# A change to a kernel

A Trainium2 kernel in Tile. Each change is traced through the code before it is run; then its result is given, and at the end why.

## The inputs

From the reference program:

~~~python
D_MODEL = 1024
BATCH = 1
SEQ = 512
DEPTH = 2
ROPE_BASE = 10000.0
NORM_EPS = 1e-6
MLA_HEADS = D_MODEL // 128
MLA_QK_NOPE = 128
MLA_QK_ROPE = 64
MLA_V_DIM = 128
MLA_Q_LORA = 3 * D_MODEL // 8
MLA_KV_LORA = D_MODEL // 8
ATTN_Q_BLOCK = 128
POOL_WINDOWS = (2, 4, 8, 16)
POOL_GROUPS = len(POOL_WINDOWS)
POOL_GROUP_DIM = D_MODEL // POOL_GROUPS
MIX_A = MLA_HEADS * MLA_V_DIM
MIX_B = POOL_GROUPS * POOL_GROUP_DIM
EVEN_MIX = MIX_A + MIX_B
EVEN_SPLITS = (MLA_Q_LORA, MLA_Q_LORA + MLA_KV_LORA, MLA_Q_LORA + MLA_KV_LORA + MLA_QK_ROPE,
               MLA_Q_LORA + MLA_KV_LORA + MLA_QK_ROPE + MIX_B)
EVEN_IN = EVEN_SPLITS[-1] + EVEN_MIX
RET_HEADS = D_MODEL // 256
RET_DK = 256
RET_DV = 512
RET_CHUNK = 128
RET_QK = RET_HEADS * RET_DK
RET_V = RET_HEADS * RET_DV
ODD_IN = 2 * RET_QK + 2 * RET_V
N_EVEN = (DEPTH + 1) // 2
N_ODD = DEPTH // 2
kernel_name = 'hybrid_mla_pool_retention_encoder'
_drawn_inputs = setup_inputs
def setup_inputs(seed: int = 0) -> dict:
    key = jax.random.key(seed)
    ks = jax.random.split(key, 24)
    f32 = jnp.float32
    nrm = lambda k, shape, scale: jax.random.normal(k, shape, f32) * scale
    gain = lambda k, shape: 1.0 + 0.05 * jax.random.normal(k, shape, f32)
    x = jax.random.normal(ks[0], (BATCH, SEQ, D_MODEL), f32)
    positions = (jnp.arange(SEQ, dtype=jnp.int32)[None, :]
                 + jax.random.randint(ks[1], (BATCH, 1), 0, 4096, dtype=jnp.int32))
    base_decay = jnp.log(2.0 ** (5.0 + jnp.arange(RET_HEADS, dtype=f32)) - 1.0)
    return {
        'x': x,
        'positions': positions,
        'a_norm_g': gain(ks[2], (N_EVEN, D_MODEL)),
        'a_w_in': nrm(ks[3], (N_EVEN, D_MODEL, EVEN_IN), D_MODEL ** -0.5),
        'a_q_norm_g': gain(ks[4], (N_EVEN, MLA_Q_LORA)),
        'a_w_uq': nrm(ks[5], (N_EVEN, MLA_Q_LORA, MLA_HEADS * (MLA_QK_NOPE + MLA_QK_ROPE)), MLA_Q_LORA ** -0.5),
        'a_kv_norm_g': gain(ks[6], (N_EVEN, MLA_KV_LORA)),
        'a_w_ukv': nrm(ks[7], (N_EVEN, MLA_KV_LORA, MLA_HEADS * (MLA_QK_NOPE + MLA_V_DIM)), MLA_KV_LORA ** -0.5),
        'a_pool_w': nrm(ks[8], (N_EVEN, POOL_GROUPS, POOL_GROUP_DIM, POOL_GROUP_DIM), POOL_GROUP_DIM ** -0.5),
        'a_pool_scale': 1.0 + 0.1 * jax.random.normal(ks[9], (N_EVEN, MIX_B), f32),
        'a_w_out': nrm(ks[10], (N_EVEN, EVEN_MIX, D_MODEL), EVEN_MIX ** -0.5),
        'r_norm_g': gain(ks[11], (N_ODD, D_MODEL)),
        'r_w_in': nrm(ks[12], (N_ODD, D_MODEL, ODD_IN), D_MODEL ** -0.5),
        'r_decay_fwd': base_decay[None, :] + 0.1 * jax.random.normal(ks[13], (N_ODD, RET_HEADS), f32),
        'r_decay_bwd': base_decay[None, :] + 0.1 * jax.random.normal(ks[14], (N_ODD, RET_HEADS), f32),
        'r_gn_g': gain(ks[15], (N_ODD, RET_V)),
        'r_w_out': nrm(ks[16], (N_ODD, RET_V, D_MODEL), RET_V ** -0.5),
        'final_norm_g': gain(ks[17], (D_MODEL,)),
    }
def setup_inputs(seed=0):
    import zlib
    import numpy as np
    out = dict(_drawn_inputs(seed))
    spreads = {}
    factors = {'a_q_norm_g': 8.0,
     'a_kv_norm_g': 8.0,
     'a_pool_scale': 5.135,
     'r_norm_g': 3.182,
     'r_gn_g': 6.355}
    for name, (base, spread) in spreads.items():
        noise = np.random.default_rng([zlib.crc32(name.encode()), seed]).standard_normal(out[name].shape)
        drawn = base * np.exp(spread * noise) if base else spread * noise
        out[name] = __import__('jax').numpy.asarray(drawn.astype(out[name].dtype))
    for name, factor in factors.items():
        out[name] = (out[name] * factor).astype(out[name].dtype)
    return out
~~~

## The kernel

This version passes the check below.

~~~python
import math
from contextlib import ExitStack
import numpy as np
import concourse.bass as bass
import concourse.tile as tile
from concourse import mybir
from concourse._compat import with_exitstack
from concourse.masks import make_identity
F32 = mybir.dt.float32
F32R = mybir.dt.float32r
I32 = mybir.dt.int32
I16 = mybir.dt.int16
AF = mybir.ActivationFunctionType
ALU = mybir.AluOpType
AX = mybir.AxisListType
P = 128
T = 512
DM = 1024
EPS = 1e-6
TWO_PI = 2.0 * math.pi
INV_2PI = 1.0 / TWO_PI
PIECES = (6.28125, 0.0019378662109375, -2.562999725341797e-06, 3.968374073792802e-09)
RND = 12582912.0
PI_LO = 3.1415925
WINDOWS = (2, 4, 8, 16)
PAD = 16
AN, QN, KVN, PSC, RN, GN = 0, 8, 11, 12, 20, 28
NVEC = 44
@with_exitstack
def trunk(ctx: ExitStack, tc: tile.TileContext, x, positions, a_norm_g, a_w_in, a_q_norm_g, a_w_uq,
          a_kv_norm_g, a_w_ukv, a_pool_w, a_pool_scale, a_w_out, r_norm_g, r_w_in, r_decay_fwd,
          r_decay_bwd, r_gn_g, r_w_out, final_norm_g, freqs, edges, x_turned, vectors, out):
    nc = tc.nc
    sb = ctx.enter_context(tc.tile_pool(name="sb", bufs=1))
    ps = ctx.enter_context(tc.tile_pool(name="ps", bufs=1, space=bass.MemoryType.PSUM))
    count = [0]
    BUFS = {"hT": 16, "xT": 8, "y": 8, "V": 8, "qk": 8, "pt": 8, "t": 9, "l1": 13,
            "raw": 4, "wH": 4, "wL": 3, "tw": 2, "x2": 2, "sm": 24}
    PBUFS = {"mm": 4, "sc": 2, "tr": 2}
    def S(tag, shape=(P, T), dt=F32):
        count[0] += 1
        return sb.tile(list(shape), dt, tag=tag, name=f"{tag}_{count[0]}", bufs=BUFS[tag])
    def C(name, shape, dt=F32):
        return sb.tile(list(shape), dt, tag=name, name=name, bufs=1)
    def PS(tag):
        count[0] += 1
        return ps.tile([P, T], F32, tag=tag, name=f"{tag}_{count[0]}", bufs=PBUFS[tag])
    mm = nc.tensor.matmul
    act = nc.scalar.activation
    V = nc.vector
    G = nc.gpsimd
    pin = tc.keep_in_program_order
    def f(ap):
        return ap.bitcast(F32)
    def mm3(pt, lH, lL, rH, rL, st, sp, pin=False):
        i = mm(pt, lhsT=lH, rhs=rH, start=st, stop=False)
        if pin:
            tc.keep_in_program_order(i)
        mm(pt, lhsT=lH, rhs=rL, start=False, stop=False)
        mm(pt, lhsT=lL, rhs=rH, start=False, stop=sp)
    cuts = [None, None]
    def split(src, tag):
        h = S(tag, dt=F32R)
        l = S(tag, dt=F32R)
        cuts[:] = nc.scalar.copy(h, src), V.tensor_sub(l, src, f(h))
        return h, l
    def wunit(src, *dims):
        return wsplit(*wload(src, *dims))
    def wload(src, *dims):
        n = int(np.prod(dims))
        names = "abc"[:len(dims)]
        pat = f"p ({' '.join(names)}) -> p {' '.join(names)}"
        kw = dict(zip(names, dims))
        raw = S("raw", (P, 1024))
        rv = raw[:, :n].rearrange(pat, **kw) if len(dims) > 1 else raw[:, :n]
        if isinstance(src, list):
            for i, one in enumerate(src):
                nc.sync.dma_start(rv[:, :, i], one)
        else:
            nc.sync.dma_start(rv, src)
        return raw, n, pat, kw, len(dims)
    def wsplit(raw, n, pat, kw, nd, cuts=1, then=lambda i: i):
        h = S("wH", (P, 1024), F32R)
        l = S("wL", (P, 1024), F32R)
        for i in range(cuts):
            c = slice(i * n // cuts, (i + 1) * n // cuts)
            then(nc.scalar.copy(h[:, c], raw[:, c]))
            then(V.tensor_sub(l[:, c], raw[:, c], f(h[:, c])))
        if nd > 1:
            return h[:, :n].rearrange(pat, **kw), l[:, :n].rearrange(pat, **kw)
        return h[:, :n], l[:, :n]
    mhalf = C("mhalf", (P, 8))[:, 0:4]
    cols = C("cols", (P, 48))[:, 0:NVEC]
    fq = C("fq", (P, 8))[:, 0:4]
    edge = C("edge", (P, 64))
    dec = C("dec", (P, 8))
    ssq = C("ssq", (P, 16))
    lg = C("lg", (P, 8))
    nlb = C("nlb", (P, 8))
    fsum = C("fsum", (P, 16))
    r2, nr2, r2s = [C(n, (P, 8))[:, 0:4] for n in ("r2", "nr2", "r2s")]
    C("fill", (P, 16))
    w_in = a_w_in[0]
    G.memset(mhalf, -0.5)
    nc.scalar.dma_start(cols, vectors)
    pin(nc.scalar.copy(fsum[:, 0:4], mhalf))
    xT = [S("xT") for _ in range(8)]
    xt = []
    def w_cols(w, c0):
        return wunit(w[:, c0:c0 + P].rearrange("(k p) n -> p k n", p=P), 8, P)
    raws = []
    def load_pair(q):
        raw = S("raw", (P, 1024))
        for i in range(2):
            k = 2 * q + i
            nc.sync.dma_start(xT[k], x_turned[k])
            nc.sync.dma_start(raw[:, i * 384:(i + 1) * 384], w_in[k * P:(k + 1) * P, 0:384])
        raws.append(raw)
    for q in range(3):
        load_pair(q)
    zero = S("t", dt=F32R)
    G.memset(f(zero), 0.0)
    warm = PS("sc")
    for i in range(8):
        mm(warm, lhsT=zero[:, 0:P], rhs=zero, start=True, stop=True)
    ident = C("ident", (P, P))
    make_identity(nc, ident)
    ones = C("ones", (P, P), F32R)
    G.memset(f(ones), 1.0)
    def col(i):
        return cols[:, i:i + 1]
    def pow_mhalf(sums, scale):
        v = S("sm", (P, 4))
        V.tensor_scalar(out=v, in0=sums, scalar1=scale, scalar2=EPS, op0=ALU.mult, op1=ALU.add)
        r = S("sm", (P, 4))
        G.tensor_tensor(out=r, in0=v, in1=mhalf, op=ALU.pow)
        return r
    def token_sums(sq):
        h, l = split(sq, "t")
        pt = PS("tr")
        tc.keep_in_program_order(mm(pt, lhsT=ones, rhs=h, start=True, stop=False))
        mm(pt, lhsT=ones, rhs=l, start=False, stop=True)
        sums = S("sm", (P, 4))
        junk = S("t")
        for t in range(4):
            tk = slice(t * P, (t + 1) * P)
            V.scalar_tensor_tensor(out=junk[:, tk], in0=pt[:, tk], scalar=1.0, in1=ident, op0=ALU.mult,
                                   op1=ALU.mult, accum_out=sums[:, t:t + 1])
        return sums
    def bcast(r, scale=1.0):
        if scale != 1.0:
            rs = S("sm", (P, 4))
            V.tensor_scalar(out=rs, in0=r, scalar1=scale, scalar2=1.0, op0=ALU.mult, op1=ALU.mult)
            r = rs
        rh = S("sm", (P, 4), F32R)
        V.tensor_copy(rh, r)
        rl = S("sm", (P, 4))
        V.tensor_sub(rl, r, f(rh))
        dh = S("t", dt=F32R)
        dl = S("t", dt=F32R)
        for t in range(4):
            tk = slice(t * P, (t + 1) * P)
            V.tensor_scalar(out=dh[:, tk], in0=ident, scalar1=f(rh)[:, t:t + 1], scalar2=1.0,
                            op0=ALU.mult, op1=ALU.mult)
            act(dl[:, tk], ident, AF.Copy, scale=rl[:, t:t + 1])
        pt = PS("tr")
        tc.keep_in_program_order(mm(pt, lhsT=ones, rhs=dh, start=True, stop=False))
        mm(pt, lhsT=ones, rhs=dl, start=False, stop=True)
        return pt
    later = []
    def tick(n):
        for _ in range(min(n, len(later))):
            later.pop(0)()
    def tables(ci, sgn, tag, work):
        r, k, kh, c, s = S(work), S(work), S(work), S(tag), S(tag)
        def ts(out, a, s1, s2, o0, o1):
            later.append(lambda: V.tensor_scalar(out=out, in0=a, scalar1=s1, scalar2=s2, op0=o0, op1=o1))
        def stt(out, a, sc, b, o1=ALU.add):
            later.append(lambda: V.scalar_tensor_tensor(out=out, in0=a, scalar=sc, in1=b, op0=ALU.mult, op1=o1))
        later.append(lambda: pin(V.tensor_scalar(out=r, in0=posf, scalar1=fq[:, ci:ci + 1], scalar2=1.0,
                                                 op0=ALU.mult, op1=ALU.mult)))
        ts(k, r, INV_2PI, RND, ALU.mult, ALU.add)
        ts(k, k, RND, 1.0, ALU.subtract, ALU.mult)
        ts(kh, k, 1.0 / 4096.0, RND, ALU.mult, ALU.add)
        ts(kh, kh, RND, 4096.0, ALU.subtract, ALU.mult)
        stt(k, kh, -1.0, k)
        for part in (kh, k):
            for pc in PIECES[:3]:
                stt(r, part, -pc, r)
        stt(k, kh, 1.0, k)
        stt(r, k, -PIECES[3], r)
        ts(k, r, INV_2PI, RND, ALU.mult, ALU.add)
        ts(k, k, RND, 1.0, ALU.subtract, ALU.mult)
        for pc in PIECES:
            stt(r, k, -pc, r)
        ts(r, r, PI_LO, -PI_LO, ALU.min, ALU.max)
        later.append(lambda: act(s, r, AF.Sin, scale=sgn))
        stt(k, r, -1.0, r, ALU.min)
        later.append(lambda: act(c, k, AF.Sin, bias=fq[:, 3:4]))
        return c, s
    hH, hL = [], []
    held = [PS("mm") for _ in range(3)]
    def x_pair(q):
        wh = S("wH", (P, 1024), F32R)
        wl = S("wL", (P, 1024), F32R)
        for i in range(2):
            k = 2 * q + i
            h = S("hT", dt=F32R)
            l = S("hT", dt=F32R)
            pin(act(h, xT[k], AF.Copy, scale=col(AN + k)))
            c = slice(i * 384, (i + 1) * 384)
            pin(nc.scalar.copy(wh[:, c], raws[q][:, c]))
            pin(V.scalar_tensor_tensor(out=l, in0=xT[k], scalar=col(AN + k), in1=f(h), op0=ALU.mult,
                                       op1=ALU.subtract))
            pin(V.tensor_sub(wl[:, c], raws[q][:, c], f(wh[:, c])))
            hH.append(h)
            hL.append(l)
        return [w[:, :768].rearrange("p (k n) -> p k n", k=2) for w in (wh, wl)]
    us = [x_pair(0)]
    load_pair(3)
    nc.sync.dma_start(fq, freqs)
    posf = S("x2")
    posi = S("V", dt=I32)
    nc.sync.dma_start(posi, positions[0].partition_broadcast(P))
    kv_raw = wload(w_in[:, 384:512].rearrange("(k p) n -> p k n", p=P), 8, P)
    for i in range(8):
        v = S("l1")
        nc.sync.dma_start(v, x[0, i // 2 * P:(i // 2 + 1) * P, i % 2 * T:(i % 2 + 1) * T])
        xt.append(v)
    for q in range(4):
        if q < 3:
            us.append(x_pair(q + 1))
        uH, uL = us[q]
        for k in (2 * q, 2 * q + 1):
            for m in range(3):
                ms = slice(m * P, (m + 1) * P)
                mm3(held[m], uH[:, k % 2, ms], uL[:, k % 2, ms], hH[k], hL[k], k == 0, k == 7)
    pin(V.tensor_copy(posf, posi))
    nc.sync.dma_start(edge, edges.partition_broadcast(P))
    nc.sync.dma_start(dec[:, 0:4], r_decay_fwd[0].partition_broadcast(P))
    nc.sync.dma_start(dec[:, 4:8], r_decay_bwd[0].partition_broadcast(P))
    def gemm_T(w, c0, nm, evac, hH, hL, first=None):
        for m in range(nm):
            uH, uL = wsplit(*first) if first else w_cols(w, c0 + m * P)
            pt = PS("mm")
            for k in range(8):
                mm3(pt, uH[:, k], uL[:, k], hH[k], hL[k], k == 0, k == 7)
            evac(m, pt)
            tick(2)
    cq = []
    def keep_R(m, pt):
        c = S("y")
        V.tensor_mul(c, pt, R)
        cq.append(c)
    for i in range(8):
        act(S("t"), xt[i], AF.Square, accum_out=ssq[:, i:i + 1])
    ss = S("sm", (P, 4))
    V.tensor_reduce(out=ss, in_=ssq[:, 0:8].rearrange("p (t q) -> p t q", q=2), axis=AX.X, op=ALU.add)
    R = C("R", (P, T))
    rp = bcast(pow_mhalf(ss, 1.0 / DM))
    nc.scalar.copy(R, rp)
    for m in range(3):
        keep_R(m, held[m])
    gemm_T(w_in, 384, 1, keep_R, hH, hL, kv_raw)
    raw = S("raw", (P, 1024))
    r3 = raw[:, 0:512].rearrange("p (k n) -> p k n", k=8)
    nc.sync.dma_start(r3, w_in[:, 512:576].rearrange("(k p) n -> p k n", p=P))
    u = S("wH", (P, 1024), F32R)
    u3 = u.rearrange("p (k n) -> p k n", k=8)
    nc.scalar.copy(u3[:, :, 0:64], r3)
    V.tensor_sub(u3[:, :, 64:128], r3, f(u3[:, :, 0:64]))
    krp = PS("sc")
    for k in range(8):
        mm(krp, lhsT=u3[:, k], rhs=hH[k], start=k == 0, stop=False)
        mm(krp, lhsT=u3[:, k], rhs=hL[k], start=False, stop=k == 7)
    def rope_rows(pt, c, s):
        raw = S("t")
        sw = S("t")
        t1 = S("t")
        nc.scalar.copy(raw, pt)
        for b in range(4):
            o = b ^ 1
            nc.sync.dma_start(sw[b * 32:(b + 1) * 32], raw[o * 32:(o + 1) * 32])
        V.tensor_mul(t1, raw, c)
        V.tensor_mul(sw, sw, s)
        V.tensor_add(t1, t1, sw)
        return t1
    kr = S("y")
    low = S("t")
    nc.scalar.copy(low[0:64], krp[64:128])
    V.tensor_add(low[0:64], krp[0:64], low[0:64])
    V.tensor_mul(kr[0:64], low[0:64], R[0:64])
    nc.scalar.copy(kr[64:128], kr[0:64])
    def norm_T(cs, n, gcol, scale):
        sq = S("t")
        act(sq, cs[0], AF.Square)
        for c in cs[1:]:
            s2 = S("t")
            act(s2, c, AF.Square)
            V.tensor_add(sq, sq, s2)
        yield
        r = pow_mhalf(token_sums(sq), 1.0 / n)
        yield
        rb = bcast(r, scale)
        H, L = [], []
        for i, c in enumerate(cs):
            t = S("t")
            V.scalar_tensor_tensor(out=t, in0=c, scalar=col(gcol + i), in1=rb, op0=ALU.mult, op1=ALU.mult)
            h, l = split(t, "l1")
            H.append(h)
            L.append(l)
        yield H, L
    GATE = 1600
    gp = C("gp", (P, 2, T))
    def gate_in(mt):
        def ev(m, pt):
            V.tensor_mul(gp[:, mt % 2], pt, R)
        gemm_T(w_in, GATE + mt * P, 1, ev, hH, hL)
    def gate_pair():
        act(gp, gp, AF.Silu)
    POOL = 576
    W = T + 2 * PAD
    WB = 576
    plu = {}
    def pool_in(gi):
        w = WINDOWS[gi]
        left = w // 2
        right = w - 1 - left
        dd = []
        def pool_ev(m, pt):
            u = S("pt", (P, WB))[:, :W]
            G.memset(u[:, 0:PAD], 0.0)
            G.memset(u[:, PAD + T:], 0.0)
            V.tensor_mul(u[:, PAD:PAD + T], pt, R)
            cur, n, step = u, W, 1
            while step < w:
                nx = S("pt", (P, WB))[:, :W]
                n -= step
                V.tensor_add(nx[:, 0:n], cur[:, 0:n], cur[:, step:step + n])
                cur = nx
                step *= 2
            at = PAD - left
            V.tensor_mul(cur[:, at:at + left], cur[:, at:at + left], edge[:, gi * 16:gi * 16 + left])
            if right:
                V.tensor_mul(cur[:, at + T - right:at + T], cur[:, at + T - right:at + T],
                             edge[:, gi * 16 + 8:gi * 16 + 8 + right])
            d = S("t")
            V.scalar_tensor_tensor(out=d, in0=cur[:, at:at + T], scalar=1.0 / w, in1=u[:, PAD:PAD + T],
                                   op0=ALU.mult, op1=ALU.subtract)
            dd.append(split(d, "qk"))
        gemm_T(w_in, POOL + gi * 256, 2, pool_ev, hH, hL)
        if gi % 2 == 0:
            plu[0] = wunit(a_pool_w[0, gi:gi + 2].rearrange("g (k p) n -> p (g k) n", p=P), 4, 256)
        return dd
    def pool_out(gi, dd, ytag, gated=False):
        plus = plu[0]
        res = []
        if not gated:
            gate_in(8 + gi * 2)
            gate_in(9 + gi * 2)
        gate_pair()
        for m in range(2):
            pt = PS("mm")
            for k in range(2):
                ms = slice(m * P, (m + 1) * P)
                mm3(pt, plus[0][:, (gi % 2) * 2 + k, ms], plus[1][:, (gi % 2) * 2 + k, ms],
                    dd[k][0], dd[k][1], k == 0, k == 1)
            y = S("t")
            V.scalar_tensor_tensor(out=y, in0=pt, scalar=col(PSC + gi * 2 + m), in1=gp[:, m],
                                   op0=ALU.mult, op1=ALU.mult)
            res.append(split(y, ytag))
        return res
    norms = [norm_T(cq[0:3], 384, QN, 192.0 ** -0.5), norm_T(cq[3:4], 128, KVN, 1.0)]
    for n in norms:
        next(n)
    dd = pool_in(0)
    for n in norms:
        next(n)
    gate_in(8)
    (qnH, qnL), (kvH, kvL) = [next(n) for n in norms]
    kvH, kvL = kvH[0], kvL[0]
    gate_in(9)
    ys = pool_out(0, dd, "y", True)
    uq = a_w_uq[0].rearrange("(k p) (h c) -> p k h c", p=P, c=192)
    ukv = a_w_ukv[0].rearrange("p (h c) -> p h c", c=256)
    wout = a_w_out[0]
    def w_out_quarter(kq, ys, evac):
        for mp in range(4):
            uH, uL = wunit(wout[kq * 512:(kq + 1) * 512, mp * 256:(mp + 1) * 256]
                           .rearrange("(k p) n -> p k n", p=P), 4, 256)
            for m2 in range(2):
                pt = PS("mm")
                for k in range(4):
                    mm3(pt, uH[:, k, m2 * P:(m2 + 1) * P], uL[:, k, m2 * P:(m2 + 1) * P],
                        ys[k][0], ys[k][1], k == 0, k == 3)
                evac(mp * 2 + m2, pt)
                tick(3)
    def add_xT(m, pt):
        V.tensor_add(xT[m], pt, xT[m])
    def values(g4):
        uH, uL = wunit(ukv[:, g4 * 4:(g4 + 1) * 4, 128:256], 4, P)
        uH = uH.rearrange("p a b -> p (a b)")
        uL = uL.rearrange("p a b -> p (a b)")
        vH, vL = [], []
        for t in range(4):
            pt = PS("mm")
            tk = slice(t * P, (t + 1) * P)
            mm3(pt, kvH[:, tk], kvL[:, tk], uH, uL, True, True)
            h, l = split(pt, "V")
            vH.append(h)
            vL.append(l)
        return vH, vL
    def q_rope(pair):
        uH, uL = wunit([uq[:, :, 2 * pair + i, 128:192] for i in range(2)], 3, 2, 64)
        pt = PS("mm")
        for k in range(3):
            mm3(pt, uH[:, k].rearrange("p a b -> p (a b)"), uL[:, k].rearrange("p a b -> p (a b)"),
                qnH[k], qnL[k], k == 0, k == 2)
        q = rope_rows(pt, CA, SA)
        s0 = S("l1", dt=F32R)
        s1 = S("l1", dt=F32R)
        nc.scalar.copy(s0[0:64], q[0:64])
        V.tensor_sub(s0[64:128], q[0:64], f(s0[0:64]))
        nc.scalar.copy(s1[64:128], q[64:128])
        V.tensor_sub(s1[0:64], q[64:128], f(s1[64:128]))
        return s0, s1
    knu = {}
    def qk_nope(h):
        uH, uL = wunit(uq[:, :, h, 0:128], 3, P)
        pt = PS("mm")
        for k in range(3):
            mm3(pt, uH[:, k], uL[:, k], qnH[k], qnL[k], k == 0, k == 2)
        q = split(pt, "qk")
        if h % 2 == 0:
            knu[0] = wunit(ukv[:, h:h + 2, 0:128], 2, P)
        uH, uL = knu[0]
        pt = PS("mm")
        mm3(pt, uH[:, h % 2], uL[:, h % 2], kvH, kvL, True, True)
        return q, split(pt, "qk")
    def scores(q, k, st):
        es = []
        for t in range(4):
            tk = slice(t * P, (t + 1) * P)
            pt = PS("sc")
            mm3(pt, q[0][:, tk], q[1][:, tk], k[0], k[1], True, False)
            mm(pt, lhsT=st[:, tk], rhs=KH, start=False, stop=False)
            mm(pt, lhsT=st[:, tk], rhs=KL, start=False, stop=True)
            mx = S("sm", (P, 4))
            V.tensor_reduce(out=mx[:, 0:1], in_=pt, axis=AX.X, op=ALU.max, negate=True)
            e = S("t")
            act(e, pt, AF.Exp, bias=mx[:, 0:1], accum_out=mx[:, 1:2])
            V.reciprocal(mx[:, 2:3], mx[:, 1:2])
            if t % 2:
                act(e, e, AF.Copy, scale=mx[:, 2:3])
            else:
                V.tensor_scalar_mul(e, e, mx[:, 2:3])
            es.append(e)
        return es
    def probs_T(es):
        pH, pL = [], []
        for j in range(4):
            pt = PS("tr")
            for t in range(4):
                nc.tensor.transpose(pt[:, t * P:(t + 1) * P], es[t][:, j * P:(j + 1) * P], ident)
            h, l = split(pt, "pt")
            pH.append(h)
            pL.append(l)
        return pH, pL
    def head_out(pp, vv, hc, g):
        pH, pL = pp
        pt = PS("mm")
        cs = slice(hc * P, (hc + 1) * P)
        for j in range(4):
            mm3(pt, vv[0][j][:, cs], vv[1][j][:, cs], pH[j], pL[j], j == 0, j == 3)
        y = S("t")
        V.tensor_mul(y, pt, g)
        return split(y, "y")
    CA, SA = tables(0, fq[:, 2:3], "l1", "V")
    ys += pool_out(1, pool_in(1), "y")
    w_out_quarter(2, ys, add_xT)
    tick(99)
    kq = rope_rows(kr, CA, SA)
    KH, KL = split(kq, "l1")
    vv = values(0)
    st = q_rope(0)
    qk = qk_nope(0)
    ys = []
    prev = None
    gate_in(0)
    for h in range(8):
        es = scores(qk[0], qk[1], st[h % 2])
        if prev is not None:
            ys.append(head_out(*prev))
        if h == 4:
            vv = values(1)
        if h < 7:
            qk = qk_nope(h + 1)
        if h < 7:
            gate_in(h + 1)
        if h % 2 == 0:
            gate_pair()
        if h == 4:
            w_out_quarter(0, ys, add_xT)
            ys = []
        if h % 2 == 0 and h < 6:
            nst = q_rope(h // 2 + 1)
        if h % 2 == 1:
            st = nst
        prev = (probs_T(es), vv, h % 4, gp[:, h % 2])
    dd2 = pool_in(2)
    ys.append(head_out(*prev))
    ys2 = pool_out(2, dd2, "V") + pool_out(3, pool_in(3), "V")
    cosr, sinr = tables(1, 1.0, "l1", "qk")
    w_out_quarter(1, ys, add_xT)
    tick(99)
    na = S("sm", (P, 8))
    V.scalar_tensor_tensor(out=na, in0=dec, scalar=-1.0, in1=dec, op0=ALU.mult, op1=ALU.min)
    ex = S("sm", (P, 8))
    act(ex, na, AF.Exp)
    den = S("sm", (P, 8))
    V.tensor_scalar(out=den, in0=ex, scalar1=2.0, scalar2=1.0, op0=ALU.add, op1=ALU.mult)
    V.reciprocal(den, den)
    z = S("sm", (P, 8))
    V.tensor_mul(z, ex, den)
    z2 = S("sm", (P, 8))
    V.tensor_mul(z2, z, z)
    acc8 = S("sm", (P, 8))
    V.tensor_scalar(out=acc8, in0=z2, scalar1=1.0 / 19, scalar2=1.0 / 17, op0=ALU.mult, op1=ALU.add)
    for n in range(15, 0, -2):
        V.tensor_mul(acc8, acc8, z2)
        V.tensor_scalar(out=acc8, in0=acc8, scalar1=1.0 / n, scalar2=1.0, op0=ALU.add, op1=ALU.mult)
    V.tensor_mul(acc8, acc8, z)
    V.tensor_scalar(out=lg, in0=dec, scalar1=0.0, scalar2=1.0, op0=ALU.min, op1=ALU.mult)
    V.scalar_tensor_tensor(out=lg, in0=acc8, scalar=-2.0, in1=lg, op0=ALU.mult, op1=ALU.add)
    V.tensor_scalar(out=nlb, in0=lg, scalar1=-1.0, scalar2=1.0, op0=ALU.mult, op1=ALU.mult)
    E = T + 3 * P
    idx = S("l1", (P, 1024), I16)[:, :E]
    idi = S("raw", (P, 1024), I32)[:, :E]
    G.iota(idi, pattern=[[1, E]], base=-3 * P, channel_multiplier=-1)
    G.tensor_copy(idx, idi)
    H2 = T // 2
    forms = [dict() for _ in range(4)]
    hH, hL = [None] * 8, [None] * 8
    wv = r_w_in[0].rearrange("(i two p) n -> p two i n", two=2, p=P)
    def vg_src(h, r, c, i):
        c0 = 4096 - c * 2048 + h * T
        return wv[:, r, 2 * i:2 * i + 2, c0:c0 + T]
    def load(tag, first, *more, then=lambda i: i):
        raw = S(tag, (P, 1024))
        v = raw.rearrange("p (a b) -> p a b", a=2)
        nc.sync.dma_start(v, first)
        for one in more:
            then(G.dma_start(v, one, accum_op=ALU.add))
        return raw
    def first_sums(h, then=lambda i: i):
        return [load("tw", vg_src(h, 0, 0, i), vg_src(h, 0, 1, i), then=then) for i in range(2)]
    tt0 = first_sums(0, pin)
    def close_layer(m, pt):
        V.tensor_add(xT[m], pt, xT[m])
        h = S("hT", dt=F32R)
        l = S("hT", dt=F32R)
        act(h, xT[m], AF.Copy, scale=col(RN + m))
        V.scalar_tensor_tensor(out=l, in0=xT[m], scalar=col(RN + m), in1=f(h), op0=ALU.mult, op1=ALU.subtract)
        hH[m], hL[m] = h, l
        for i, name in enumerate((("A11", "A21"), ("A12", "A22"))[m % 2]):
            forms[m // 2][name] = (h[:, i * H2:(i + 1) * H2], l[:, i * H2:(i + 1) * H2])
    w_out_quarter(3, ys2, close_layer)
    def sums_of_halves(i):
        e, o = S("t"), S("t")
        for z, m in ((e, 2 * i), (o, 2 * i + 1)):
            act(z, xT[m], AF.Copy, scale=col(RN + m))
        z3, z4 = S("t"), S("t")
        one, two = slice(0, H2), slice(H2, T)
        V.tensor_sub(z3[:, one], o[:, two], e[:, two])
        V.tensor_sub(z4[:, one], e[:, one], e[:, two])
        V.scalar_tensor_tensor(out=z3[:, two], in0=z3[:, one], scalar=-1.0, in1=e[:, one],
                               op0=ALU.mult, op1=ALU.subtract)
        V.scalar_tensor_tensor(out=z4[:, two], in0=o[:, one], scalar=-1.0, in1=z3[:, two],
                               op0=ALU.mult, op1=ALU.subtract)
        spare = ["l1"] * 6 + ["x2"] * 2
        for z, names in ((z3, ("S1", "S2")), (z4, ("S3", "S4"))):
            hl = []
            for j in range(2):
                tag = "pt" if z is z3 else spare[2 * i + j]
                hl.append(S(tag, dt=F32R))
            h, l = hl
            nc.scalar.copy(h, z)
            V.tensor_sub(l, z, f(h))
            for j, name in enumerate(names):
                forms[i][name] = (h[:, j * H2:(j + 1) * H2], l[:, j * H2:(j + 1) * H2])
    def decay(h):
        e = gp.rearrange("p a b -> p (a b)")[:, :E]
        V.tensor_scalar(out=e, in0=idx, scalar1=nlb[:, 4 + h:5 + h], scalar2=1.0, op0=ALU.mult, op1=ALU.mult)
        V.scalar_tensor_tensor(out=e, in0=idx, scalar=lg[:, h:h + 1], in1=e, op0=ALU.mult, op1=ALU.min)
        act(e, e, AF.Exp)
        return [e[:, (3 - j) * P:(3 - j) * P + T] for j in range(4)]
    wr = r_w_in[0]
    wo = r_w_out[0]
    acc = [[None] * 2 for _ in range(4)]
    ss2 = S("sm", (P, 8))
    def residual(hf):
        pts = [PS(tag) for tag in ("tr", "tr", "sc", "sc")]
        for t in range(4):
            for k in range(4):
                nc.tensor.transpose(pts[t][:, k * P:(k + 1) * P], xT[hf * 4 + k][:, t * P:(t + 1) * P], ident)
        yield
        for t in range(4):
            acc[t][hf] = S("xT")
            nc.scalar.copy(acc[t][hf], pts[t])
        yield
        for t in range(4):
            act(S("t"), acc[t][hf], AF.Square, accum_out=ss2[:, hf * 4 + t:hf * 4 + t + 1])
        yield
    def qk_gemm(c0, n=2, then=None):
        pts = []
        def ev(m, pt):
            pts.append(pt)
            if then and m == 0:
                then()
        gemm_T(wr, c0, n, ev, hH, hL)
        return pts
    def rope_pair(pts, tag):
        a, b, c, d = S("t"), S("t"), S("t"), S("t")
        V.tensor_mul(a, pts[0], cosr)
        V.tensor_mul(c, pts[0], sinr)
        V.tensor_mul(b, pts[1], sinr)
        V.tensor_mul(d, pts[1], cosr)
        V.tensor_sub(a, a, b)
        V.tensor_add(c, c, d)
        return split(a, tag), split(c, tag)
    def vg(h, tt=None, behind=((), ()), mid=None):
        tags = dict(X=("mm", "mm"), Z=("mm", "tr"), Y=("mm", "sc"))
        ps_ = {n: [PS(t) for t in tt] for n, tt in tags.items()}
        def product(name, a, ws, first):
            for i in range(2):
                wh, wl = S("wH", (P, 1024), F32R), S("wL", (P, 1024), F32R)
                nc.scalar.copy(wh, ws[i])
                V.tensor_sub(wl, ws[i], f(wh))
                last = i == 1
                for p in range(2):
                    o = ps_[a][p]
                    for k2 in range(2):
                        c = slice(k2 * T, (k2 + 1) * T)
                        lh, ll = (x[:, p * P:(p + 1) * P] for x in forms[2 * i + k2][name])
                        mm(o, lhsT=lh, rhs=wh[:, c], start=first and i == 0 and k2 == 0, stop=False,
                           skip_group_check=True)
                        mm(o, lhsT=lh, rhs=wl[:, c], start=False, stop=False, skip_group_check=True)
                        mm(o, lhsT=ll, rhs=wh[:, c], start=False, stop=last and k2 == 1, skip_group_check=True)
        vv = [None] * 4
        gs = [None] * 4
        def value(t, src):
            sm = S("sm", (P, 4))
            act(src, src, AF.Copy, scale=nr2[:, t:t + 1], accum_out=sm[:, 0:1])
            V.tensor_scalar(out=sm[:, 1:2], in0=sm[:, 0:1], scalar1=-1.0 / T, scalar2=1.0, op0=ALU.mult, op1=ALU.mult)
            hh = S("V", dt=F32R)
            ll = S("V", dt=F32R)
            act(hh, src, AF.Identity, bias=sm[:, 1:2])
            V.scalar_tensor_tensor(out=ll, in0=src, scalar=sm[:, 1:2], in1=f(hh), op0=ALU.add, op1=ALU.subtract)
            vv[t] = (hh, ll)
        rng = range(2)
        def src(r, c, i):
            return vg_src(h, r, c, i)
        b11 = [load("raw", src(0, 0, i)) for i in rng]
        if tt is None:
            tt = first_sums(h)
        with ExitStack() as queue:
            for i in behind[0]:
                queue.enter_context(tc.issue_after(i.ins))
            product("A11", "X", b11, True)
        if mid:
            mid()
        p1 = [S("t") for _ in rng]
        for p in rng:
            nc.scalar.copy(p1[p], ps_["X"][p])
        b22 = [load("raw", src(1, 1, i)) for i in rng]
        with ExitStack() as queue:
            for i in behind[1]:
                queue.enter_context(tc.issue_after(i.ins))
            product("S1", "Z", tt, True)
        v = [S("t") for _ in rng]
        for p in rng:
            V.tensor_add(v[p], ps_["Z"][p], p1[p])
        t3 = [load("raw", src(0, 1, i), src(1, 1, i), then=pin) for i in rng]
        for i in rng:
            V.tensor_add(tt[i], tt[i], b22[i])
        product("S4", "Z", b22, False)
        b21 = [load("raw", src(1, 0, i)) for i in rng]
        product("S2", "Y", tt, True)
        u2 = [S("t") for _ in rng]
        for p in rng:
            V.tensor_add(u2[p], ps_["Y"][p], p1[p])
            V.tensor_add(u2[p], ps_["Z"][p], u2[p])
            value(p, u2[p])
        for i in rng:
            V.tensor_add(tt[i], tt[i], b21[i])
        product("S3", "Y", t3, False)
        for p in rng:
            V.tensor_add(v[p], ps_["Y"][p], v[p])
            value(2 + p, v[p])
        product("A12", "X", b21, False)
        for p in rng:
            gs[p] = S("l1")
            act(gs[p], ps_["X"][p], AF.Silu, scale=r2[:, p:p + 1])
        product("A22", "Y", tt, False)
        for p in rng:
            c = S("l1")
            V.tensor_add(c, ps_["Y"][p], p1[p])
            act(c, c, AF.Silu, scale=r2[:, 2 + p:3 + p])
            gs[2 + p] = c
        return vv, gs
    def r_scores(q, k, ds, tag):
        ss = []
        for j in range(4):
            tk = slice(j * P, (j + 1) * P)
            pt = PS("sc")
            for i in range(2):
                mm3(pt, k[i][0][:, tk], k[i][1][:, tk], q[i][0], q[i][1], i == 0, i == 1, i == 0 and j == 0)
            s = S("t")
            V.scalar_tensor_tensor(out=s, in0=pt, scalar=r2s[:, j:j + 1], in1=ds[j], op0=ALU.mult, op1=ALU.mult)
            ss.append(split(s, tag))
        return ss
    def r_head_out(ss, vv, gs, tag):
        ys = []
        sq = S("sm", (P, 4))
        def turn(t):
            pt = PS("tr")
            for m in range(4):
                nc.tensor.transpose(pt[:, m * P:(m + 1) * P], gs[t][:, m * P:(m + 1) * P], ident)
            ys.append(split(pt, tag))
        for t in range(4):
            tk = slice(t * P, (t + 1) * P)
            pt = PS("mm")
            for j in range(4):
                mm3(pt, ss[j][0][:, tk], ss[j][1][:, tk], vv[j][0], vv[j][1], j == 0, j == 3)
            V.tensor_mul(gs[t], pt, gs[t])
            act(S("t"), pt, AF.Square, scale=r2[:, t:t + 1], accum_out=sq[:, t:t + 1])
            if t:
                turn(t - 1)
        return ys, sq, lambda: turn(3)
    def out_scale(sq):
        rs = pow_mhalf(sq, 1.0 / T)
        V.tensor_mul(rs, rs, r2)
        return rs
    def out_weights(h, i, hf):
        raw = wload(wo[h * T + i * 256:h * T + (i + 1) * 256, hf * T:(hf + 1) * T]
                    .rearrange("(k p) n -> p k n", p=P), 2, T)[0]
        wh, wl = S("wH", (P, 1024), F32R), S("wL", (P, 1024), F32R)
        for k in range(2):
            g = col(GN + h * 4 + i * 2 + k)
            c = slice(k * T, (k + 1) * T)
            act(wh[:, c], raw[:, c], AF.Copy, scale=g)
            V.scalar_tensor_tensor(out=wl[:, c], in0=raw[:, c], scalar=g, in1=f(wh[:, c]),
                                   op0=ALU.mult, op1=ALU.subtract)
        return wh, wl
    def r_out(h, ys, rs, last=False, mid=None):
        for hf in range(2):
            us = [out_weights(h, i, hf) for i in range(2)]
            for t in range(4):
                n = 2 if last and hf == 1 and t == 3 else 1
                for c in range(n):
                    cs = slice(c * T // n, (c + 1) * T // n)
                    pt = PS("mm")
                    for k in range(4):
                        ks = slice(k * P, (k + 1) * P)
                        w = slice((k % 2) * T + cs.start, (k % 2) * T + cs.stop)
                        mm3(pt[:, :T // n], ys[t][0][:, ks], ys[t][1][:, ks], us[k // 2][0][:, w],
                            us[k // 2][1][:, w], k == 0, k == 3)
                    if mid and hf == 0 and t == 0:
                        mid()
                    a = acc[t][hf][:, cs]
                    V.scalar_tensor_tensor(out=a, in0=pt[:, :T // n], scalar=rs[:, t:t + 1], in1=a,
                                           op0=ALU.mult, op1=ALU.add)
                    if last:
                        finish(t, hf, c, n)
    gF = []
    scaled = {}
    mean = {}
    def finish(t, hf, c, n):
        cs = slice(c * T // n, (c + 1) * T // n)
        a = acc[t][hf][:, cs]
        junk = S("t")
        at = 8 + c if n > 1 else hf * 4 + t
        if n > 1 and c == n - 1:
            V.scalar_tensor_tensor(out=junk[:, cs], in0=a, scalar=1.0, in1=a, op0=ALU.mult, op1=ALU.mult,
                                   accum_out=fsum[:, at:at + 1])
        else:
            act(junk[:, cs], a, AF.Square, accum_out=fsum[:, at:at + 1])
        if c == 0:
            scaled[t, hf] = S("t")
        if c == n - 1 and n > 1:
            i = V.scalar_tensor_tensor(out=mean[t][:, 0:1], in0=fsum[:, at:at + 1], scalar=1.0 / DM,
                                       in1=mean[t][:, 0:1], op0=ALU.mult, op1=ALU.add)
            with tc.issue_after(i.ins):
                V.tensor_mul(scaled[t, hf][:, cs], a, gF[hf][:, cs])
        else:
            V.tensor_mul(scaled[t, hf][:, cs], a, gF[hf][:, cs])
        if hf == 0:
            mean[t] = S("sm", (P, 4))
            V.tensor_scalar(out=mean[t][:, 0:1], in0=fsum[:, at:at + 1], scalar1=1.0 / DM, scalar2=EPS,
                            op0=ALU.mult, op1=ALU.add)
            return
        if c < n - 1 or n == 1:
            V.scalar_tensor_tensor(out=mean[t][:, 0:1], in0=fsum[:, at:at + 1], scalar=1.0 / DM,
                                   in1=mean[t][:, 0:1], op0=ALU.mult, op1=ALU.add)
        if c == n - 1:
            scale_out(t)
    def scale_out(t):
        s1 = mean[t][:, 2:3]
        G.tensor_tensor(out=s1, in0=mean[t][:, 0:1], in1=mhalf[:, 0:1], op=ALU.pow)
        def part(t, i, engine, queue):
            b, s = scaled[t, i], mean[t][:, 2:3]
            if engine is nc.scalar:
                act(b, b, AF.Copy, scale=s)
            else:
                engine.tensor_scalar(out=b, in0=b, scalar1=s, scalar2=1.0, op0=ALU.mult, op1=ALU.mult)
            queue.dma_start(out[0, t * P:(t + 1) * P, i * T:(i + 1) * T], b)
        if t < 3:
            part(t, 0, G, nc.sync)
        if t < 2:
            part(t, 1, G, nc.sync)
        if t == 3:
            part(2, 1, nc.scalar, nc.sync)
            part(3, 0, V, nc.sync)
            part(3, 1, nc.scalar, nc.scalar)
    pend = None
    for h in range(4):
        A, B = ("qk", "y") if h % 2 == 0 else ("y", "qk")
        if h == 0:
            res = [residual(0), residual(1)]
            next(res[0])
            pq = qk_gemm(0, 1)
            sums_of_halves(0)
            sums_of_halves(1)
            next(res[0])
            pq += qk_gemm(P, 1)
            pk = qk_gemm(1024, 1)
            sums_of_halves(2)
            sums_of_halves(3)
            q = rope_pair(pq, A)
            rotated = list(cuts)
            next(res[0])
            for _ in range(3):
                next(res[1])
        else:
            pq = qk_gemm(h * 256, then=pend[2])
            pk = qk_gemm(1024 + h * 256, 1)
            rs = out_scale(pend[1])
            q = rope_pair(pq, A)
        k = rope_pair(pk + qk_gemm(1024 + h * 256 + P, 1), A)
        if h == 0:
            rotated = (rotated, list(cuts))
            with tc.issue_after(cuts[1].ins):
                V.tensor_add(ss2[:, 0:4], ss2[:, 0:4], ss2[:, 4:8])
                V.tensor_copy(r2, pow_mhalf(ss2[:, 0:4], 1.0 / DM))
            V.tensor_scalar(out=nr2, in0=r2, scalar1=-1.0, scalar2=1.0, op0=ALU.mult, op1=ALU.mult)
            V.tensor_scalar(out=r2s, in0=r2, scalar1=0.0625, scalar2=1.0, op0=ALU.mult, op1=ALU.mult)
        else:
            r_out(h - 1, pend[0], rs)
        if h == 0:
            ss = []
            vv, gs = vg(h, tt0, rotated, lambda: ss.extend(r_scores(q, k, decay(0), B)))
        else:
            ss = r_scores(q, k, decay(h), B)
            vv, gs = vg(h)
        pend = r_head_out(ss, vv, gs, A)
    for i in range(2):
        gt = S("y" if A == "qk" else "qk")
        nc.scalar.dma_start(gt, final_norm_g[i * T:(i + 1) * T].partition_broadcast(P))
        gF.append(gt)
    rs = out_scale(pend[1])
    r_out(3, pend[0], rs, last=True, mid=pend[2])
_INS = ['x', 'positions', 'a_norm_g', 'a_w_in', 'a_q_norm_g', 'a_w_uq', 'a_kv_norm_g', 'a_w_ukv',
        'a_pool_w', 'a_pool_scale', 'a_w_out', 'r_norm_g', 'r_w_in', 'r_decay_fwd', 'r_decay_bwd',
        'r_gn_g', 'r_w_out', 'final_norm_g']
def _constants():
    def inv(dim):
        e = (np.arange(0, dim, 2, dtype=np.float32) / np.float32(dim)).astype(np.float64)
        return (np.float32(1.0) / np.power(10000.0, e).astype(np.float32)).astype(np.float32)
    p = np.arange(P)
    freqs = np.stack([inv(64)[p % 32], inv(256)[p], np.where(p % 64 < 32, -1.0, 1.0),
                      np.full(P, math.pi / 2)], axis=1).astype(np.float32)
    edges = np.ones((4, 2, 8), np.float32)
    for g, w in enumerate(WINDOWS):
        left = w // 2
        right = w - 1 - left
        for i in range(left):
            edges[g, 0, i] = w / (i + right + 1)
        for i in range(right):
            edges[g, 1, i] = w / (left + right - i)
    return freqs, edges.reshape(64)
def kernel(**inputs):
    import concourse.bacc as _bacc
    from concourse.bass_utils import run_bass_kernel_spmd as _run
    nc = _bacc.Bacc("TRN2", target_bir_lowering=False, num_devices=1, dynamic_dma_scratch_size=1024)
    arrays, args = {}, []
    given = {n: np.ascontiguousarray(inputs[n]) for n in _INS}
    given['freqs'], given['edges'] = _constants()
    given['x_turned'] = np.ascontiguousarray(given['x'][0].T).reshape(8, P, T)
    given['vectors'] = np.ascontiguousarray(np.concatenate(
        [given[n].reshape(-1, P) for n in ('a_norm_g', 'a_q_norm_g', 'a_kv_norm_g', 'a_pool_scale', 'r_norm_g',
                                           'r_gn_g')]).T)
    for name, a in given.items():
        arrays[f"in_{name}_dram"] = a
        args.append(nc.dram_tensor(f"in_{name}_dram", a.shape, mybir.dt.from_np(a.dtype), kind="ExternalInput").ap())
    args.append(nc.dram_tensor("out_0_dram", (1, T, DM), F32, kind="ExternalOutput").ap())
    with tile.TileContext(nc) as tc:
        trunk(tc, *args)
    r = _run(nc, [arrays], core_ids=[0])
    return r.results[0]["out_0_dram"]
~~~

## The check

Each version is built for the chip and then run in the instruction-level simulator with its race detector on. The run must end, and the outputs must be finite and agree with the reference within bounds. A version can fail by a data race, a semaphore race, a deadlock, NaN or inf, wrong values, a read of memory that it has not written, or a refusal by the build. The simulator fills memory that was never written with NaN and refuses most reads of bytes that still belong to an earlier tile. Tile gives a tile its slot at its first write; tiles of one tag take their slots in the order in which the code first writes them, while other ready work may be reordered; a deadlock over slots is found when the kernel is built.

## Change 1, to the kernel above

~~~diff
--- before.py
+++ after.py
@@ -424,6 +424,11 @@
         nc.scalar.copy(s1[64:128], q[64:128])
         V.tensor_sub(s1[0:64], q[64:128], f(s1[64:128]))
         return s0, s1
+    def swapped(s0, s1):
+        sw = S("x2", dt=F32R)
+        nc.scalar.copy(sw[64:128], f(s0[0:64]))
+        nc.scalar.copy(sw[0:64], f(s1[64:128]))
+        return s0, s1, sw
     knu = {}
     def qk_nope(h):
         uH, uL = wunit(uq[:, :, h, 0:128], 3, P)
@@ -437,14 +442,23 @@
         pt = PS("mm")
         mm3(pt, uH[:, h % 2], uL[:, h % 2], kvH, kvL, True, True)
         return q, split(pt, "qk")
-    def scores(q, k, st):
+    def scores(q, k, st, h):
         es = []
+        halves = (st[h % 2], st[2]) if h % 2 == 0 else (st[2], st[h % 2])
+        pts = [None] * 4
         for t in range(4):
             tk = slice(t * P, (t + 1) * P)
-            pt = PS("sc")
-            mm3(pt, q[0][:, tk], q[1][:, tk], k[0], k[1], True, False)
-            mm(pt, lhsT=st[:, tk], rhs=KH, start=False, stop=False)
-            mm(pt, lhsT=st[:, tk], rhs=KL, start=False, stop=True)
+            if t % 2 == 0:
+                pts[t] = PS("sc")
+            pt = pts[t]
+            mm3(pt, q[0][:, tk], q[1][:, tk], k[0], k[1], t % 2 == 0, False)
+            mm(pt, lhsT=st[h % 2][:, tk], rhs=KH, start=False, stop=t % 2 == 1)
+            if t % 2 == 0:
+                pts[t + 1] = PS("sc")
+                for u in range(2):
+                    rows = slice(u * 64, (u + 1) * 64)
+                    mm(pts[t + u], lhsT=halves[u][rows, (t + u) * P:(t + u + 1) * P], rhs=KL[rows], start=u == 1,
+                       stop=u == 0)
             mx = S("sm", (P, 4))
             V.tensor_reduce(out=mx[:, 0:1], in_=pt, axis=AX.X, op=ALU.max, negate=True)
             e = S("t")
@@ -482,13 +496,13 @@
     kq = rope_rows(kr, CA, SA)
     KH, KL = split(kq, "l1")
     vv = values(0)
-    st = q_rope(0)
+    st = swapped(*q_rope(0))
     qk = qk_nope(0)
     ys = []
     prev = None
     gate_in(0)
     for h in range(8):
-        es = scores(qk[0], qk[1], st[h % 2])
+        es = scores(qk[0], qk[1], st, h)
         if prev is not None:
             ys.append(head_out(*prev))
         if h == 4:
@@ -505,7 +519,7 @@
         if h % 2 == 0 and h < 6:
             nst = q_rope(h // 2 + 1)
         if h % 2 == 1:
-            st = nst
+            st = swapped(*nst) if h < 7 else None
         prev = (probs_T(es), vv, h % 4, gp[:, h % 2])
     dd2 = pool_in(2)
     ys.append(head_out(*prev))
~~~

### Trace

1. The hunks, in order.
 - New helper `swapped(s0, s1)`: allocates one `x2` tile (F32R, [128, 512]) and fills it with two ScalarE copies across the 64-row boundary.
 - `scores` takes the whole `st` and `h`. It allocates the `sc` banks in pairs, replaces the full `st`×`KL` matmul by a 64-row one, and moves start/stop flags.
 - The prologue wraps `q_rope(0)` in `swapped`.
 - The loop call becomes `scores(qk[0], qk[1], st, h)`.
 - At odd `h`, `st = swapped(*nst) if h < 7 else None`.

2. Contents of the swapped tile. `q_rope` leaves `s0[0:64]` = high part of the even head, `s0[64:128]` = its low part, `s1[64:128]` = high part of the odd head, and `s1[0:64]` = its low part. `swapped` gives `sw[64:128]` = high of even and `sw[0:64]` = high of odd. For even h, `halves = (st[0], st[2])`: u=0 takes `s0[0:64]`, u=1 takes `sw[64:128]`, both high of even. For odd h, `(st[2], st[1])`: u=0 takes `sw[0:64]`, u=1 takes `s1[64:128]`, both high of odd. Every row range read has a writer.

3. Do rows 0:64 and 64:128 of `KL` hold the same values? `nc.scalar.copy(kr[64:128], kr[0:64])` duplicates the source. `freqs` uses `p % 32` and the sign uses `p % 64 < 32`, so the tables repeat every 64 rows. `rope_rows` swaps blocks by `b ^ 1`, inside each half. Both halves of `KL` are therefore equal.

4. Arithmetic. Before, the rope term was high·KH + low·KH + high·KL + low·KL. `st[h % 2]` × `KH` still gives the first two, and the half matmul gives high·KL. Only low·KL is gone, a product of two rounding remainders, and `mm3` drops that same kind everywhere else. Values stay within the scheme's accuracy.

5. PSUM flags by hand.
 - t=0: `pts[0]` allocated. `mm3` start True, then KH with `stop=t % 2 == 1` = False. `pts[1]` allocated. u=0 writes `pts[0]` from `halves[0][0:64, 0:128]`, start False, stop True. u=1 writes `pts[1]` from `halves[1][64:128, 128:256]`, start True, stop False.
 - t=1: `mm3` with start False, then KH with stop True.
 - t=2 and t=3 repeat this with columns 256:384 and 384:512.
 Each bank gets one start, first, covering 128 output partitions × 512 columns, so all has_written bits are cleared and then set. The later accumulations cover the same region. The two groups are in different banks, so neither start clears the other's bits.

6. Row tiles. Is there a write from two row tiles into one bank at once? The Trainium skill's PSUM page says different row tiles must not access one bank at the same time. The two 64-row matmuls can overlap, since their row groups 0-63 and 64-127 are disjoint, but they write `pts[t]` and `pts[t+1]`, two separate banks. The other pairs are full KH then u=0 in `pts[t]`, and u=1 then full `mm3` in `pts[t+1]`. There a 128-row matmul shares row groups with the 64-row one, so it is not a disjoint tile. The tensor-engine page states that matmuls start and complete in program order. The measured collision concerned tiles of one tiling mode. No two disjoint row tiles meet in a bank here.

7. Legality of the half matmuls. `lhsT` and `rhs` both start at partition 0 or both at 64, which that page permits as row positions. Output starts at partition 0 with M=128, N=512, one bank. Both operands are F32R; `sw` is declared F32R and written by ScalarE from values already in that form. The ScalarE copies move between 64-row halves starting at 0 and 64, as the existing `nc.scalar.copy(low[0:64], krp[64:128])` also does. Nothing printed restricts F32R with 64 rows.

8. `sc` slots, PBUFS 2. `pts[2]` needs `pts[0]` free: its reduce and Exp come in trip 0 and need only u=0's stop. `pts[3]` is first written in trip 2, after trip 1's readers of `pts[1]`. Across heads, the next `pts[0]` waits for `pts[2]`'s readers. No cycle.

9. `x2` slots, BUFS 2. `posf` holds one until `tables(1, ...)` runs after the head loop. `sw` of pair 0 takes the other. The pair-1 `sw` comes at the end of h=1, after `scores(1)`, the last reader of the first. Must it take `posf`'s slot? Slots come from a free pool, so the one released by the old `sw` serves. The later `["x2"] * 2` spares follow the last read of `posf` and of the last `sw` (head 7). This closes.

10. `l1` slots, BUFS 13, need care because lifetimes of `s0` and `s1` change. Live at `scores(0)`: 6 for qnH/qnL, 2 for kvH/kvL, CA, SA, KH, KL = 12. One slot remains for both `s0` and `s1`. The earlier kernel fits because head 0 reads only `s0`; `s1` takes that slot after `scores(0)` releases it, before `scores(1)`. Does the change make head 0 need `s1`? It reads `st[0]` and `st[2]`, and `sw[0:64]` is copied from `s1`. But head 0 reads only `sw[64:128]`: `halves[1][rows, ...]` with rows 64:128. That half is written by the first copy, from `s0[0:64]`.

11. Continuing step 10: with dependences taken by overlapping rows, `scores(0)` waits for `s0` and the first copy only. `s0` is released, `s1` gets the slot, the second copy fills `sw[0:64]`, disjoint from what head 0 read, and head 1 reads `sw[0:64]` and `s1`. For pair 1: `s0` waits for `scores(1)`, head 2 reads `s0` and `sw[64:128]`, `s1` follows, and head 3 reads `s1` and `sw[0:64]`. Pair 2 is the same. CA and SA end with `q_rope(3)` in h=4, which relaxes the last pair. If instead dependences were kept per whole tile, head 0 would wait for `s1`, which waits for head 0: a deadlock found at build. Tracking is by access history over access patterns, which favours the row view, but its granularity in SBUF is not spelled out.

12. `t` slots, BUFS 9. The rotated `q` stays held until `s1` is written, as before; `swapped` adds no `t` tile. `x2` tiles add none either, so this pressure is unchanged.

13. Names and last trips. `nst` is set at h=0, 2, 4 and consumed at h=1, 3, 5; at h=7 `st = None` and nothing reads it. SBUF does not grow, since `x2` already had two 2 KiB slots. `swapped` at odd h comes after `scores(h)`, so the old tuple is finished with.

14. Weighing. Values, flags, banks and row operands all hold. The riskiest new access is head 0's read of `sw` while `s1` still lacks an `l1` slot; it closes through `halves[u][rows, ...]` touching only the rows written by `nc.scalar.copy(sw[64:128], f(s0[0:64]))`. The remaining doubts are a slot deadlock under coarser tracking and, less so, a row-tile bank rule. The forecast is a pass.

Verdict before the run: it passes the check (chance of passing: 70 in 100).

### Result

The version passed the check.

## Why change 1 passed

A near version deadlocked:

~~~text
DeadlockException: Deadlock detected!
Tile tw_1078_4646 (needed by I-4647, InstDMACopy from kernel.py::563) is waiting for a slot of tag 'tw' of pool 'sb' (bufs=2); all of that tag's slots are held by tw_770_3323, tw_771_3326.
Tile l1_250_1113 (needed by I-1114, InstTensorCopy from kernel.py::427) is waiting for a slot of tag 'l1' of pool 'sb' (bufs=14); all of that tag's slots are held by l1_132_578, l1_133_579, l1_135_584, l1_136_585, l1_138_590, l1_139_591, l1_146_613, l1_147_614, l1_163_679, l1_164_680, l1_224_1037, l1_225_1038, l1_248_1107, l1_249_1108.
[cut]
~~~

From that version to this one:

~~~diff
--- before.py
+++ after.py
@@ -35,5 +35,5 @@
     ps = ctx.enter_context(tc.tile_pool(name="ps", bufs=1, space=bass.MemoryType.PSUM))
     count = [0]
-    BUFS = {"hT": 16, "xT": 8, "y": 8, "V": 8, "qk": 8, "pt": 8, "t": 9, "l1": 14,
+    BUFS = {"hT": 16, "xT": 8, "y": 8, "V": 8, "qk": 8, "pt": 8, "t": 9, "l1": 13,
             "raw": 4, "wH": 4, "wL": 3, "tw": 2, "x2": 2, "sm": 24}
     PBUFS = {"mm": 4, "sc": 2, "tr": 2}
@@ -257,5 +257,5 @@
     ss = S("sm", (P, 4))
     V.tensor_reduce(out=ss, in_=ssq[:, 0:8].rearrange("p (t q) -> p t q", q=2), axis=AX.X, op=ALU.add)
-    R = S("x2")
+    R = C("R", (P, T))
     rp = bcast(pow_mhalf(ss, 1.0 / DM))
     nc.scalar.copy(R, rp)
@@ -424,7 +424,9 @@
         nc.scalar.copy(s1[64:128], q[64:128])
         V.tensor_sub(s1[0:64], q[64:128], f(s1[64:128]))
-        sw = S("l1", dt=F32R)
-        nc.scalar.copy(sw[64:128], q[0:64])
-        nc.scalar.copy(sw[0:64], q[64:128])
+        return s0, s1
+    def swapped(s0, s1):
+        sw = S("x2", dt=F32R)
+        nc.scalar.copy(sw[64:128], f(s0[0:64]))
+        nc.scalar.copy(sw[0:64], f(s1[64:128]))
         return s0, s1, sw
     knu = {}
@@ -495,5 +497,5 @@
     KH, KL = split(kq, "l1")
     vv = values(0)
-    st = q_rope(0)
+    st = swapped(*q_rope(0))
     qk = qk_nope(0)
     ys = []
@@ -518,5 +520,5 @@
             nst = q_rope(h // 2 + 1)
         if h % 2 == 1:
-            st = nst
+            st = swapped(*nst) if h < 7 else None
         prev = (probs_T(es), vv, h % 4, gp[:, h % 2])
     dd2 = pool_in(2)
~~~

At `scores(0)` tag `l1` has 13 slots. Twelve are held: six for qnH/qnL, two for kvH/kvL, and CA, SA, KH, KL. `s0` takes the last one, so `s1` cannot be written until head 0 has finished with `s0`. Head 0 therefore must not need `s1`.

`nc.scalar.copy(sw[64:128], f(s0[0:64]))` keeps this right, with `sw = S("x2", dt=F32R)`. The tile is outside `l1`, its upper half comes from `s0`, and `halves[u][rows, ...]` reads only that half for head 0. The copy from `s1` fills the other half, which head 1 reads.

The near version took `sw` from `l1` with 14 slots. Its message lists 14 holders: the same twelve plus `l1_248_1107` and `l1_249_1108`, which fit `s0` and `s1`. `l1_250_1113`, the `sw`, waits. Head 0 needs `sw` before it can release `s0`, and head 1 comes later, so nothing frees a slot. The `tw` line most likely names work stuck behind this.

`R = S("x2")` there left `x2` full with `posf`. `R = C("R", (P, T))` frees that slot, and that one slot serves every pair, since each old `sw` is released after its last reader, `scores(h)` at odd `h`. The rule, a first write needs a free slot of its tag, comes from the check's text and the message.

The trace in hindsight. The forecast was right. Steps 10 and 11 decided it: 6 + 2 + 4 = 12 `l1` tiles held, one slot for `s0` and then `s1`, and head 0 reading only the half of `sw` copied from `s0`. Step 9 closed the `x2` count. Step 11 rested on a guess, "Tracking is by access history over access patterns"; the pass settles that the unwritten half of `sw` does not hold head 0 back. Step 6 leaves the mix of 64-row and 128-row matmuls in one bank open for the chip: not run.

To carry over. When a change adds a tile that the first consumer of a pair needs, count the slots of its tag held at that moment, and check that neither the tile nor the rows read wait for a slot that this consumer must release.
